# A change to a kernel

A Trainium2 kernel in raw Bass. Each change is traced through the code before it is run; then its result is given, and at the end why.

## The inputs

From the reference program:

~~~python
D_MODEL = 1024
BATCH = 1
SEQ = 512
DEPTH = 1
CHUNK = 64
Q_BLOCK = 128
N_MEM = 256
MIX_WIDTH = D_MODEL
FOX_WIDTH = MIX_WIDTH // 2
HGRN_WIDTH = MIX_WIDTH - FOX_WIDTH
FOX_HEAD_DIM = 64
FOX_HEADS = FOX_WIDTH // FOX_HEAD_DIM
HGRN_KEY_DIM = 128
HGRN_HEADS = HGRN_WIDTH // HGRN_KEY_DIM
HGRN_VAL_DIM = HGRN_WIDTH // HGRN_HEADS
X_HEADS = 4
X_HEAD_DIM = D_MODEL // X_HEADS
D_FF = 4 * D_MODEL
EPS = 1e-6
SPLITS = (FOX_WIDTH, FOX_WIDTH, FOX_WIDTH, FOX_HEADS, HGRN_WIDTH, HGRN_WIDTH, HGRN_WIDTH, HGRN_WIDTH)
IN_COLS = sum(SPLITS)
DEPTH_2 = 2
GRID_W = 64
POOL_WINDOWS = (2, 4, 8, 16)
N_POOL_GROUPS = 4
POOL_GROUP_DIM = D_MODEL // 8
POOL_DIM = N_POOL_GROUPS * POOL_GROUP_DIM
ATT_HEADS = 8
ATT_KV_HEADS = 2
ATT_HEAD_DIM = D_MODEL // 16
ATT_Q_DIM = ATT_HEADS * ATT_HEAD_DIM
ATT_KV_DIM = ATT_KV_HEADS * ATT_HEAD_DIM
ROPE_THETA = 10000.0
EVEN_IN_DIM = POOL_DIM + ATT_Q_DIM + 2 * ATT_KV_DIM
EVEN_MIX_DIM = POOL_DIM + ATT_Q_DIM
MLSTM_HEADS = 8
CONV_K = 5
def setup_inputs(seed=0):
    out = dict(first_inputs(seed))
    for name, value in second_inputs(seed + 1).items():
        if name != "x":
            out[name + "_2"] = value
    return out
def setup_inputs(seed=0):
    import zlib
    import numpy as np
    out = dict(_drawn_inputs(seed))
    spreads = {}
    factors = {'norm_mix_g': 3.332,
     'hgrn_lb_logits': 8.0,
     'hgrn_norm_g': 6.187,
     'norm_x_g': 8.0,
     'norm_mem_g': 8.0,
     'norm_ff_g': 2.985,
     'ev_b_pool_2': 6.106,
     'ev_q_gain_2': 8.0,
     'ev_k_gain_2': 8.0,
     'od_conv_b_2': 25.502}
    for name, (base, spread) in spreads.items():
        noise = np.random.default_rng([zlib.crc32(name.encode()), seed]).standard_normal(out[name].shape)
        drawn = base * np.exp(spread * noise) if base else spread * noise
        out[name] = __import__('jax').numpy.asarray(drawn.astype(out[name].dtype))
    for name, factor in factors.items():
        out[name] = (out[name] * factor).astype(out[name].dtype)
    return out
~~~

## The kernel

This version passes the check below. Parts that the changes do not touch are left out, as marked.

~~~python
from contextlib import ExitStack
import numpy as np
import concourse.bass as bass
from concourse import mybir
F32 = mybir.dt.float32
F32R = mybir.dt.float32r
BF16 = mybir.dt.bfloat16
U32 = mybir.dt.uint32
ALU = mybir.AluOpType
ACT = mybir.ActivationFunctionType
AX = mybir.AxisListType.X
P = 128
D = 1024
S = 512
KC = D // P
# ... lines 16 to 18 left out
UC = 256
FF1 = 4096
FF2 = 2816
FOX_H, FOX_D = 8, 64
# ... lines 23 to 32 left out
V_MIX, V_X, V_MEM, V_FF, V_FINAL, V_LB, V_HG, V_C, V_BPOOL, V_SPOOL, V_CW, V_CB, V_QG, V_KG = (
# ... lines 34 to 37 left out
    def add(w, k0, kc, c0, cols, blocks=2):
# ... lines 39 to 92 left out
UNITS, AT = plan()
N_UNITS = len(UNITS)
BLOCK0 = [sum(u[5] for u in UNITS[:n]) for n in range(N_UNITS + 1)]
BY_ACT = [u[0].startswith("ffn_w1") for u in UNITS for _ in range(u[5])]
TAKEN = [sum(not x for x in BY_ACT[:b]) for b in range(len(BY_ACT) + 1)]
SILUS = [sum(x for x in BY_ACT[:b]) for b in range(len(BY_ACT) + 1)]
FOX_UNIT = 7
FOX_FILL = (BLOCK0[FOX_UNIT], BLOCK0[AT["out"][0]])
# ... lines 101 to 104 left out
V_FILL = (BLOCK0[AT["od_in"][0] + 10], BLOCK0[AT["od_in"][0] + 13])
def bank(b):
    if FOX_FILL[0] <= b < FOX_FILL[1]:
        return 2 + b % 2
    return 4 + b % 2 if V_FILL[0] <= b < V_FILL[1] else b % 4
def last_in_bank(b):
# ... lines 111 to 117 stand in the diff
    _q += _count
ATT = {
    "fox": dict(heads=FOX_H, step0=0, pv0=0, pvh=1, q0=Q0["mix"], col0=0),
    "cross": dict(heads=X_H, step0=32, pv0=8, pvh=2, q0=Q0["x_att"], col0=0),
    "grid": dict(heads=GA_H, step0=48, pv0=16, pvh=1, q0=Q0["ev_mix"], col0=4),
}
NORMS = {n: i for i, n in enumerate(("mix", "x", "ff1", "ev", "ff2_0", "od", "ff2_1"))}
SQ0 = {n: 8 * (i - 1) + (8 if i > NORMS["ev"] else 0) for n, i in NORMS.items() if i}
# ... lines 126 to 139 left out
def ranges(name):
    starts = sorted(v[0] for v in AT.values())
    n = AT[name][0]
    return n, starts[starts.index(n) + 1]
# ... lines 144 to 152 left out
def bass_block_pair(nc, a, out):
# ... lines 154 to 161 left out
    raw = [place(f"raw{i}", [P, KC, UC], F32)[0] for i in range(2)]
    wH = [place(f"wH{i}", [P, KC, UC], F32R)[0] for i in range(2)]
    wL = [place(f"wL{i}", [P, KC, UC], F32R)[0] for i in range(2)]
    xT = place("xT", [P, KC, S], F32)[0]
    hnH, HN = place("hnH", [P, KC, S], F32R)
    hnL = place("hnL", [P, KC, S], F32R)[0]
    uH, UHOFF = place("uH", [P, KC, S], F32R)
    uL, ULOFF = place("uL", [P, KC, S], F32R)
# ... lines 170 to 172 left out
    cols = place("cols", [P, P], F32)[0]
# ... lines 174 to 177 left out
    T, TOFF = [], []
# ... lines 179 to 182 left out
    R, ROFF = [], []
# ... lines 184 to 192 left out
    ssum, SSOFF = place("ssum", [P, S], F32)
# ... lines 194 to 315 left out
    with ExitStack() as ctx:
        ps = [ctx.enter_context(nc.psum_tensor(f"ps{i}", [P, S], F32)) for i in range(8)]
        def sem(name):
            return ctx.enter_context(nc.semaphore(name))
        raw_in = [sem(f"raw_in{i}") for i in range(2)]
        w_hi, w_lo = sem("w_hi"), sem("w_lo")
        blk_done = sem("blk_done")
        blk_taken = sem("blk_taken")
        op_t, op_hi, op_lo = sem("op_t"), sem("op_hi"), sem("op_lo")
        sq_done, sq_added, sum_done, root_done, inv_done, bc_done = (
            sem("sq_done"), sem("sq_added"), sem("sum_done"), sem("root_done"), sem("inv_done"), sem("bc_done"))
# ... lines 327 to 332 stand in the diff
        sc_done, mx_done, ex_done, pn_done, tp_done, pt_done, pv_done = (
            sem("sc_done"), sem("mx_done"), sem("ex_done"), sem("pn_done"), sem("tp_done"), sem("pt_done"), sem("pv_done"))
        f_hi = sem("f_hi")
        f_l, f_rows, f_out, f_bc = sem("f_l"), sem("f_rows"), sem("f_out"), [sem(f"f_bc{i}") for i in range(2)]
        lvl_in = sem("lvl_in")
        h_act, h_fk, h_ln = sem("h_act"), sem("h_fk"), sem("h_ln")
        h_in, h_cast, h_lt, h_lh, h_ll, h_x = sem("h_in"), sem("h_cast"), sem("h_lt"), sem("h_lh"), sem("h_ll"), sem("h_x")
        h_e, h_q, h_k, h_pl, h_at = sem("h_e"), sem("h_q"), sem("h_k"), sem("h_pl"), sem("h_at")
        h_qb, h_kd, h_kt, h_kts, h_sp, h_st, h_o, h_os = (
            sem("h_qb"), sem("h_kd"), sem("h_kt"), sem("h_kts"), sem("h_sp"), sem("h_st"), sem("h_o"), sem("h_os"))
        h_sq, h_sum, h_rs, h_inv, h_bc = sem("h_sq"), sem("h_sum"), sem("h_rs"), sem("h_inv"), sem("h_bc")
        mem_in, m_root, m_n, m_tr, m_t = sem("mem_in"), sem("m_root"), sem("m_n"), sem("m_tr"), sem("m_t")
        ada_in = [sem(f"ada_in{i}") for i in range(ADA_RING)]
        ada_step = sem("ada_step")
        ada_acc, ada_mm, mod_done = sem("ada_acc"), sem("ada_mm"), sem("mod_done")
        relu_done, silu_done = sem("relu_done"), sem("silu_done")
        e_ms, e_root, e_inv = sem("e_ms"), sem("e_root"), sem("e_inv")
        e_bc = sem("e_bc")
        v_tr, v_row = sem("v_tr"), sem("v_row")
        ev_in, g_sq, g_sum, g_rs, g_n, g_rot, g_roped, g_dup, g_kd = (
            sem("ev_c_in"), sem("g_sq"), sem("g_sum"), sem("g_rs"), sem("g_n"), sem("g_rot"), sem("g_roped"), sem("g_dup"), sem("g_kd"))
        g_qh, g_ql, g_kl = sem("g_qh"), sem("g_ql"), sem("g_kl")
        p_done, p_mm = sem("p_done"), sem("p_mm")
        gain_in, c_pad, c_y, c_silu, o_sig = sem("gain_in"), sem("c_pad"), sem("c_y"), sem("c_silu"), sem("o_sig")
# ... lines 357 to 372 left out
        def _(sp):
            def load(n, value=None, src=None):
                w, k0, kc, c0, c, _ = UNITS[n]
                if n >= 2:
                    sp.wait_ge(w_lo, halves((n if value is None else value) - 1))
                if src is None:
                    src = weight_view(w)[:, k0:k0 + kc, c0:c0 + c]
                sp.dma_start(raw[n % 2][:, 0:kc, 0:c], src).then_inc(raw_in[n % 2], 16)
# ... lines 381 to 393 left out
            sp.wait_ge(f_rows, 1)
            sp.dma_start(frows, frow[0][:]).then_inc(f_out, 16)
            sp.wait_ge(f_out, 16)
            gates_everywhere(0)
            gates_everywhere(1)
            for h in range(2, FOX_H):
                load(FOX_UNIT + h)
                gates_everywhere(h)
            sp.wait_ge(mx_done, 3 * FOX_H)
            sp.dma_start(hraw[:], a["hsums"].rearrange("l s t -> s l t")).then_inc(h_in, 16)
            load(AT["out"][0])
            sp.wait_ge(h_cast, 1)
            sp.dma_start(lvl[:], a["levels"].rearrange("l s t -> s l t")).then_inc(lvl_in, 16)
            loads(AT["out"][0] + 1, AT["out"][0] + 4)
            sp.wait_ge(op_lo, Q0["mix"] + 8)
            for mb in range(2):
                sp.dma_start(mtok[:, mb, :], a["mem"][0, mb * P:(mb + 1) * P, :]).then_inc(mem_in, 16)
            loads(AT["out"][0] + 4, AT["ff1"][0])
            def load_ada(layer, i, m):
                group = ADA_GROUP[layer]
                sp.wait_ge(ada_acc, i * group + (24 * layer + m + 1))
                adav = a["ada_w_2"][layer].rearrange("(k p) n -> p k n", p=P)
                sp.dma_start(adaw[m % ADA_RING][:], adav[:, :, bass.ds(i * (group * UC) + m * UC, UC)]).then_inc(
                    ada_in[m % ADA_RING], 16)
# ... lines 418 to 424 stand in the diff
                    else:
                        load(n0 + u, i * 8 + (n0 + u), w2v[:, bass.ds(i * KC, KC), (u - 4) * UC:(u - 3) * UC])
                    load_ada(0, i, u)
            loads(n0 + 24, n0 + 32)
            loads(AT["ev_in"][0], AT["ev_out"][0])
            sp.wait_ge(mod_done, 5)
            sp.dma_start(cosb[:], a["rope"][0]).then_inc(ev_in, 16)
            sp.dma_start(sinb[:], a["rope"][1]).then_inc(ev_in, 16)
            sp.dma_start(wpool[:], a["ev_w_pool_2"][0].rearrange("g c d -> c g d")).then_inc(ev_in, 16)
            sp.dma_start(icnt[:], a["icount"].rearrange("(o g) t -> o g t", o=1).to_broadcast([P, 4, S])).then_inc(ev_in, 16)
            loads(AT["ev_out"][0], AT["ff2_0"][0])
            def gated_ffn(layer):
                n0 = AT[f"ff2_{layer}"][0]
                w1v, w3v, w2v = (weight_view(f"ffn_w{j}_2.{layer}") for j in (1, 3, 2))
                with sp.Fori(0, 2) as i:
# ... lines 440 to 448 left out
            sp.wait_ge(op_lo, Q0["ev_mix"] + 8)
# ... lines 450 to 474 left out
        def _(pool):
            def low(n, value=None):
                _, _, kc, _, c, _ = UNITS[n]
# ... lines 478 to 501 left out
            n0 = AT["ff1"][0]
# ... lines 503 to 515 left out
            for grp, w in enumerate(WINDOWS):
                pool.wait_ge(blk_taken, TAKEN[BLOCK0[AT["ev_in"][0]] + 7 + grp])
                src, half = pu[:, grp, :], 1
                for lev in range(grp + 1):
# ... lines 520 to 522 left out
                    dst = pw[lev % 2]
# ... lines 524 to 532 left out
            def gated_ffn(layer):
                n0 = AT[f"ff2_{layer}"][0]
# ... lines 535 to 576 left out
        def _(act):
# ... lines 578 to 582 left out
            def high(n, i=None, du=0, db=0):
                if n >= N_UNITS:
                    return
                _, _, kc, _, c, _ = UNITS[n]
                act.wait_ge(raw_in[n % 2], add(None if i is None else i * (8 * du), 16 * (n // 2 + 1)))
                if n >= 2:
                    act.wait_ge(blk_done, add(None if i is None else i * db, BLOCK0[n - 1]))
                nc.scalar.activation(wH[n % 2][:, 0:kc, 0:c], raw[n % 2][:, 0:kc, 0:c], ACT.Copy).then_inc(w_hi, 1)
            def squares(name, b, js, gain=None):
                for j in js:
                    act.wait_ge(blk_taken, TAKEN[b + j + 1])
                    for g in range(1 if gain is None else 2):
                        q = SQ0[name] + (j if gain is None else 2 * j + g)
                        local = q - SQ0[name]
                        if local >= 2:
                            act.wait_ge(sq_added, ADD0[name] + local - 1)
                        elif NORMS[name] >= 2:
# ... lines 600 to 612 stand in the diff
                nc.scalar.activation(root, ps[6][:, 0:4], ACT.Sqrt, bias=eps, scale=1.0 / D).then_inc(root_done, 1)
            def high_op(q, dstH, src, wait, bias=None):
                act.wait_ge(*wait)
                if bias is None:
                    nc.scalar.activation(dstH, src, ACT.Copy).then_inc(op_hi, 1)
# ... lines 618 to 629 stand in the diff
                c = ATT[kind]
                ns = c["heads"] * TB
                width = {"cross": M_MEM, "grid": S}[kind]
                late = 3 if kind == "grid" else 0
                for s in range(ns + 7 + late):
# ... lines 635 to 643 left out
                    if 0 <= t < ns:
# ... lines 645 to 649 left out
                        nc.scalar.activation(pT[h % 2][:, 0:nj, i * P:(i + 1) * P],
                                             ps[6 + (c["step0"] + t) % 2][:, 0:nj * P].rearrange("p (j t) -> p j t", j=nj),
                                             ACT.Copy).then_inc(pt_done, 1)
# ... lines 653 to 704 left out
            def decay(h, g):
# ... lines 706 to 713 left out
                if g < 8:
                    to = dd[h % 2][:, 4 * (g // 4):4 * (g // 4) + 4, g % 4 * P:(g % 4 + 1) * P]
                    src = ps[4 + (g + 1) % 2][:].rearrange("p (l t) -> p l t", l=4)
                else:
                    if h:
                        act.wait_ge(h_kd, h)
                    to, src = ed[:], ps[5][:]
# ... lines 721 to 757 left out
            def heads_high(x):
                o, scale = x % 4, FOX_D ** -0.5 if x < 4 else 1.0
# ... lines 760 to 809 left out
            nc.scalar.activation(mstat[:, 4:6], mstat[:, 0:2], ACT.Sqrt, bias=eps, scale=1.0 / D).then_inc(m_root, 1)
            high(n + 3)
            for half in range(2):
                squares("x", BLOCK0[n], range(2 * half, 2 * half + 2))
                if half:
                    high(n + 4)
                for j in range(4 * half, 4 * half + 4):
                    high_op(Q0["mem"] + j, memH[:, j, :], mT[j % 2][:], (m_t, j + 1))
            m = AT["xkv"][0]
            squares("x", BLOCK0[n], range(4, 6))
            high(m + 1)
            squares("x", BLOCK0[n], range(6, KC))
            nc.scalar.activation(warm, eps, ACT.Sqrt)
            n = AT["xkv"][0]
            high(n + 2)
            roots("x")
            for u in range(2, 8):
                high(n + u + 1)
                if u >= 4:
                    norm_high(Q0["x_norm"], 2 * (u - 4))
                    norm_high(Q0["x_norm"], 2 * (u - 4) + 1)
            for n in range(*ranges("xq")):
# ... lines 832 to 844 stand in the diff
                            act.wait_ge(blk_taken, i * 16 + (t0 + 2 * u + c - 1))
                            nc.scalar.activation(R[c][:], ps[(b0 + 2 * u + c) % 4][:], ACT.Relu).then_inc(relu_done, 1)
                    if not last:
                        high(n0 + u + 2, i, 8, 16)
                    elif u < 4:
                        high(n0 + u + 2, i, 8, 16)
# ... lines 851 to 858 stand in the diff
            roots("ev")
            act.wait_ge(e_ms, 1)
            nc.scalar.activation(root2, nt3, ACT.Sqrt).then_inc(e_root, 1)
            norm_highs(Q0["ev_norm"], lambda j: mod[:, j:j + 1], AT["ev_in"][0] + 1)
            n = AT["ev_in"][0]
            b = TAKEN[BLOCK0[n]]
            def head_norm_square(p):
                j = HEAD_ORDER[p]
                act.wait_ge(blk_taken, b + (p + 2 if p else 1))
                nc.scalar.activation(gs[:, j, :], evq[:, j, :], ACT.Square).then_inc(g_sq, 1)
            def head_norm_roots(ps_):
                for p in ps_:
                    act.wait_ge(g_sum, p + 1)
                    chain(nc.scalar.activation(gs[:, HEAD_ORDER[p], :], ps[SUM_BANK[p]][:], ACT.Ln, bias=eps, scale=1.0 / 64))
                for p in ps_:
                    nc.scalar.activation(gs[:, HEAD_ORDER[p], :], gs[:, HEAD_ORDER[p], :], ACT.Exp, scale=-0.5).then_inc(g_rs, 1)
            nc.scalar.preload_act_table_set("natural_log_exp_and_others")
            high(n + 2)
# ... lines 877 to 901 left out
            def gated_ffn(layer):
                name = f"ff2_{layer}"
                n0, b0 = AT[name]
                q0 = Q0[name + "_u"]
                t0, s0 = TAKEN[b0], SILUS[b0]
                def pair(p, i=None):
                    last = 0 if i is not None else 1
# ... lines 909 to 1018 left out
        def _(dve):
# ... lines 1020 to 1024 left out
            def norm_add(name, j, twice=False):
                for g in range(2 if twice else 1):
                    q = SQ0[name] + (2 * j + g if twice else j)
                    acc = (ssum, gsum)[g]
                    if j == 0 and g == 0:
                        dve.wait_ge(sum_done, NORMS[name] - 1)
                    dve.wait_ge(sq_done, q + 1)
                    if j == 0:
                        nc.vector.tensor_copy(acc[:], sq[q % 2][:]).then_inc(sq_added, 1)
# ... lines 1034 to 1047 stand in the diff
                return nc.vector.scalar_tensor_tensor(out=r, in0=t, scalar=1.5, in1=r, op0=ALU.add, op1=ALU.mult)
            def inverse_root(name):
                if NORMS[name]:
                    dve.wait_ge(root_done, NORMS[name] + 1)
                    dve.wait_ge(bc_done, NORMS[name])
                else:
                    dve.wait_ge(astep, TB)
                mean = (ps[6][:, 0:4] if NORMS[name] else msq, 1.0 / D)
                chain(nc.vector.tensor_scalar(nt1, *mean, EPS, ALU.mult, ALU.add))
                dve.wait_ge(root_done, NORMS[name] + 1)
                chain(nc.vector.reciprocal(rootinv, root))
                newton(rootinv, nt1, nt2).then_inc(inv_done, 1)
            def low_op(q, dstL, src, dstH, bias=None):
                dve.wait_ge(op_hi, q + 1)
                if bias is None:
                    nc.vector.tensor_tensor(dstL, src, dstH.bitcast(F32), ALU.subtract).then_inc(op_lo, 1)
# ... lines 1064 to 1073 stand in the diff
                    ins = nc.vector.scalar_tensor_tensor(out=T[(q0 + j) % 2][:], in0=xT[:, j, :], scalar=gain(j), in1=ps[bank][:],
                                                         op0=ALU.mult, op1=ALU.mult)
                    ins.then_inc(op_t, 1)
                    if j:
                        low(j - 1)
                    if j % 2:
# ... lines 1080 to 1088 stand in the diff
            def take(b, out_ap, in_ap, scale=None):
                dve.wait_ge(blk_done, b + 1)
                if scale is None:
                    nc.vector.tensor_copy(out_ap, in_ap).then_inc(blk_taken, 1)
                else:
                    nc.vector.tensor_scalar(out_ap, in_ap, scale, None, ALU.mult).then_inc(blk_taken, 1)
            def residual(b, j, gate=None, value=None):
                dve.wait_ge(blk_done, (b if value is None else value) + 1)
                if gate is None:
                    nc.vector.tensor_tensor(xT[:, j, :], ps[b % 4][:], xT[:, j, :], ALU.add).then_inc(blk_taken, 1)
                else:
                    nc.vector.scalar_tensor_tensor(out=xT[:, j, :], in0=ps[b % 4][:], scalar=gate(j), in1=xT[:, j, :],
                                                   op0=ALU.mult, op1=ALU.add).then_inc(blk_taken, 1)
            def attention(kind, beside={}):
# ... lines 1103 to 1156 left out
            for _ in normed_steps("mix", col(V_MIX), Q0["mix_norm"]):
# ... lines 1158 to 1175 left out
            for o in range(4):
                dve.wait_ge(f_hi, o + 1)
                for dst, half in ((qe[o][64:128, :], slice(0, 64)), (qd[o][0:64, :], slice(64, 128))):
                    high = (qe, qd)[half.start // 64][o][half, :]
# ... lines 1180 to 1324 left out
            steps_x = normed_steps("x", col(V_X), Q0["x_norm"])
            for u in range(8):
# ... lines 1327 to 1332 left out
                if u == 1:
                    inverse_root("x")
                if u >= 3:
                    next(steps_x)
            n, b = AT["xq"]
            for j in range(KC):
# ... lines 1339 to 1348 stand in the diff
                acc = adacc[m % 2][:]
                dve.wait_ge(ada_in[m % ADA_RING], i * (16 * group // ADA_RING) + 16 * (24 * layer // ADA_RING + m // ADA_RING + 1))
                dve.wait_ge(ada_mm, i * group + (24 * layer + m + 1))
                for k in range(KC):
                    if k == 0:
                        ins = nc.vector.tensor_scalar(acc, adaw[m % ADA_RING][:, 0, :], condc[:, 0:1], None, ALU.mult)
                    else:
                        dve.wait_ge(ada_step, i * (7 * group) + (7 * (24 * layer + m) + k))
# ... lines 1357 to 1362 stand in the diff
                at = bass.ds(i * n + 48 * layer, n)
                nc.vector.tensor_tensor(mod[:, at], ps[5][:, 0:n], adab[:, at], ALU.add).then_inc(mod_done, 1)
            def plus_one(layer):
                done = (4, 7)[layer]
                dve.wait_ge(mod_done, done)
# ... lines 1368 to 1373 stand in the diff
                    dve.wait_ge(relu_done, i * 8 + (2 * u + c + 1))
                    dve.wait_ge(op_lo, i * 8 + (q - 1))
                    nc.vector.scalar_tensor_tensor(out=T[q % 2][:], in0=ps[b % 4][:], scalar=0.0, in1=R[c][:],
                                                   op0=ALU.max, op1=ALU.mult).then_inc(blk_taken, 1)
# ... lines 1378 to 1394 stand in the diff
            for u in range(4):
                hidden(u, 3)
            residual_and_sums(b0 + 56, "ev", None, True)
            def mcol(t, layer, part):
                return lambda j: t[:, layer * 48 + part * 8 + j:layer * 48 + part * 8 + j + 1]
            dve.wait_ge(root_done, NORMS["ev"] + 1)
            dve.wait_ge(bc_done, NORMS["ev"])
# ... lines 1402 to 1407 left out
            dve.wait_ge(inv_done, NORMS["ev"] + 1)
# ... lines 1409 to 1411 left out
            for _ in normed_steps("ev", lambda j: gm[:, j:j + 1], Q0["ev_norm"], mcol(mod, 0, 0), 5):
# ... lines 1413 to 1424 left out
            def head_gain(p):
                j = HEAD_ORDER[p]
                dve.wait_ge(g_rs, p + 1)
                gain = small[:, 148:149] if j < 4 else cols[:, V_KG:V_KG + 1]
# ... lines 1429 to 1483 left out
            def gated_ffn(layer):
                name = f"ff2_{layer}"
                n0, b0 = AT[name]
                q0 = Q0[name + "_u"]
                def pair(p, i=None):
                    last = 0 if i is not None else 1
# ... lines 1490 to 1594 left out
            def heads_out(h, d):
# ... lines 1596 to 1603 left out
                for i in range(TB):
                    num = ps[6 + i // 2][:, (i % 2) * 129:(i % 2) * 129 + ML_V]
                    dst = hs[:, i, h * P:(h + 1) * P]
# ... lines 1607 to 1668 left out
        def _(pe):
# ... lines 1670 to 1687 left out
            def feature_unit(n, xh, xl, tokens=S, need=None, i=None, du=0, dt=0, ds=0, beside=None, between=None, whole=False):
                units, taken, silus = (None,) * 3 if i is None else (i * du, i * dt, i * ds)
                unit_ready(n, units)
                kc = UNITS[n][2]
                blocks = range(UNITS[n][5])
                def chunk(c, k):
                    cs = slice(c * P, (c + 1) * P)
                    ins = parts(ps[(BLOCK0[n] + c) % 4][:, 0:tokens], (wH[n % 2][:, k, cs], wL[n % 2][:, k, cs]),
                                (xh[:, k, :], xl[:, k, :]), k == 0, k == kc - 1)
                    if k == kc - 1:
                        ins.then_inc(blk_done, 1)
                if need is None:
                    for c in blocks:
                        if c and between is not None:
                            between()
                        bank_free(BLOCK0[n] + c, taken, silus)
                        for k in range(kc):
                            if c == 0 and k == kc // 2:
                                unit_whole(n, units)
                            chunk(c, k)
                else:
                    for c in blocks:
                        bank_free(BLOCK0[n] + c, taken, silus)
                    for k in range(kc):
                        if beside is not None:
                            beside(k)
                        pe.wait_ge(op_lo if whole else op_hi, need(k))
                        if k == kc // 2:
                            unit_whole(n, units)
                        for c in blocks:
                            cs = slice(c * P, (c + 1) * P)
                            for w in (wH, wL):
                                nc.tensor.matmul(ps[(BLOCK0[n] + c) % 4][:, 0:tokens], w[n % 2][:, k, cs], xh[:, k, :],
                                                 start=w is wH and k == 0, stop=False)
                        pe.wait_ge(op_lo, need(k))
                        for c in blocks:
                            cs = slice(c * P, (c + 1) * P)
                            ins = nc.tensor.matmul(ps[(BLOCK0[n] + c) % 4][:, 0:tokens], wH[n % 2][:, k, cs], xl[:, k, :],
                                                   start=False, stop=k == kc - 1)
                            if k == kc - 1:
                                ins.then_inc(blk_done, 1)
# ... lines 1729 to 1744 left out
            def norm_sum(name, twice=False):
                n = 2 if twice else 1
                pe.wait_ge(sq_added, ADD0[name] + 7 * n)
                for x in range(TB * n):
                    nc.tensor.matmul(ps[6][:, x:x + 1], (ssum, gsum)[x // TB][:, x % TB * P:(x % TB + 1) * P], ones[:, 0:1],
                                     start=x == 0, stop=False)
                for x in range(TB * n):
                    if x % TB == 0:
                        pe.wait_ge(sq_done, SQ0[name] + 7 * n + x // TB + 1)
                    last = sq[(SQ0[name] + 7 * n + x // TB) % 2]
                    ins = nc.tensor.matmul(ps[6][:, x:x + 1], last[:, x % TB * P:(x % TB + 1) * P], ones[:, 0:1],
                                           start=False, stop=x == TB * n - 1)
                ins.then_inc(sum_done, 1)
# ... lines 1758 to 1761 left out
            def norm_broadcast(name):
                pe.wait_ge(inv_done, NORMS[name] + 1)
                broadcast(rootinv, 4).then_inc(bc_done, 1)
            def norm(name):
                norm_sum(name)
                norm_broadcast(name)
            def chunks_of(q0):
                return lambda k: q0 + k + 1
            def all_chunks_of(q0):
                return lambda k: q0 + KC
            def attention(kind):
# ... lines 1773 to 1776 left out
                def scores(g, h, i):
                    hp, blk, ts = (h % 2) * 64, h // 2, slice(i * P, (i + 1) * P)
                    dst = ps[4 + g % 2]
# ... lines 1780 to 1859 left out
            def recurrence_units():
                for u in range(FOX_UNIT, AT["out"][0]):
                    unit_ready(u)
                    unit_whole(u)
                    for c in range(2):
                        b = BLOCK0[u] + c
                        bank_free(b)
                        for k in range(2 * KC if u >= FOX_UNIT + 6 else KC):
                            w = wH[u % 2], wL[u % 2]
                            if u >= FOX_UNIT + 6:
# ... lines 1870 to 1874 left out
                                last = end and pos == 1
                            else:
# ... lines 1877 to 1879 left out
                                end, last = k in (KC // 2 - 1, KC - 1), k == KC - 1
# ... lines 1881 to 1884 left out
            def fox_attention():
                ns = FOX_H * TB
                beside = recurrence_units()
                pe.wait_ge(blk_taken, TAKEN[FOX_FILL[0]])
                for s in range(ns + 4):
                    if s < ns:
# ... lines 1891 to 1894 left out
                        dst = ps[4 + s % 2]
# ... lines 1896 to 1923 left out
            def decays(h, x):
# ... lines 1925 to 1936 left out
                dst = ps[4 + (x + 1) % 2]
# ... lines 1938 to 2034 left out
            def memory_transposes(half):
                pe.wait_ge(m_n, 2)
                for j in range(4 * half, 4 * half + 4):
                    if j >= 4:
                        pe.wait_ge(op_lo, Q0["mem"] + j - 3)
# ... lines 2040 to 2044 left out
            for u in range(1, 4):
                if u == 1:
                    output_chunks(1, range(KC // 2, KC))
                else:
                    feature_unit(n + u, uH, uL, between=lambda: memory_transposes(u - 2))
            n = AT["xkv"][0]
            for u in range(8):
                if u < 4:
                    feature_unit(n + u, memH, memL, M_MEM, need=chunks_of(Q0["mem"]) if u == 0 else None)
                else:
                    token_unit(n + u, memH, memL, ((0,), (1,)))
                if u == 1:
                    norm_sum("x")
                if u == 2:
                    norm_broadcast("x")
# ... lines 2060 to 2069 stand in the diff
                if m == 0:
                    pe.wait_ge(mod_done, i + (1, 5)[layer])
# ... lines 2072 to 2094 stand in the diff
            pe.wait_ge(e_inv, 1)
            broadcast(msq, 5).then_inc(bc_done, 1)
            pe.wait_ge(inv_done, NORMS["ev"] + 1)
            broadcast(rootinv, 4).then_inc(e_bc, 1)
# ... lines 2099 to 2140 left out
            def gated_ffn(layer):
                name = f"ff2_{layer}"
                n0, b0 = AT[name]
                q0 = Q0[name + "_u"]
                with pe.Fori(0, 2) as i:
                    for u in range(12):
                        inside = sums_inside(1, i, u, u == 8) if layer == 0 else {}
# ... lines 2148 to 2201 left out
            def out_rows(h, d):
# ... lines 2203 to 2207 left out
                for i in range(TB):
                    dst = ps[6 + i // 2][:, (i % 2) * 129:(i % 2) * 129 + 129]
                    js = range(0, i + 1) if d == 0 else range(i, TB)
# ... lines 2211 to 2238 left out
            beside = values_beside()
# ... lines 2240 to 2257 left out
            for u, n in enumerate(range(*ranges("od_out"))):
                feature_unit(n, uH, uL, need=chunks_of(Q0["od_mix"]) if u == 0 else None,
                             beside=transposes_beside if u == 0 else None)
# ... lines 2261 to 2327 left out
~~~

## The check

Each version is built for the chip and then run in the instruction-level simulator with its race detector on. The run must end, and the outputs must be finite and agree with the reference within bounds. A version can fail by a data race, a semaphore race, a deadlock, NaN or inf, wrong values, a read of memory that it has not written, or a refusal by the build. The simulator fills memory that was never written with NaN and refuses most reads of bytes that still belong to an earlier tile. The race detector takes semaphore waits and drains, with what follows from them, as order. Queue order serves between TensorE's matmuls and transposes, except in the row-tile case below; on another engine it does not order a compute instruction's write after an earlier compute instruction's read, whatever the distance. It also counts as data races, when nothing orders them, two engines on one PSUM bank and 32-partition quadrant, reads included; two matmuls from different row tiles of one tiling mode into one bank and quadrant; and two Pool instructions in which different Q7 cores both read or both write the same 16 partitions, the cores being counted from each operand's start partition. A wait on an engine's compute instruction covers its earlier compute instructions. Most reads of SBUF or PSUM bytes last written under another tensor's name are refused, padding included.

## Change 1, to the kernel above

~~~diff
--- before.py
+++ after.py
@@ -111,7 +111,7 @@
     return b - 2 if FOX_FILL[0] <= b < FOX_FILL[1] or V_FILL[0] + 2 <= b < V_FILL[1] else b - 4
 Q0 = {}
 _q = 0
-for _name, _count in (("mix_norm", 8), ("mix", 8), ("mem", 8), ("x_norm", 8), ("x_att", 8), ("ff1_norm", 8),
+for _name, _count in (("mix_norm", 8), ("mix", 8), ("mem", 8), ("x_norm", 8), ("x_att", 8), ("ff1_raw", 8), ("ff1_norm", 8),
                       ("ff1_u", 32), ("ev_norm", 8), ("ev_mix", 8), ("ff2_0_norm", 8), ("ff2_0_u", 22),
                       ("od_norm", 8), ("od_mix", 8), ("ff2_1_norm", 8), ("ff2_1_u", 22)):
     Q0[_name] = _q
@@ -327,6 +327,7 @@
         cst_in, csts_in, x_in, vec_in, vec_tr, vec_cols = sem("cst_in"), sem("csts_in"), [sem(f"x_in{i}") for i in range(TB)], sem("vec_in"), sem("vec_tr"), sem("vec_cols")
         x_tr, x_cols, x_last = sem("x_tr"), sem("x_cols"), sem("x_last")
         setup, setup_d = sem("setup"), sem("setup_d")
+        bc_copied = sem("bc_copied")
         dstep = sem("dstep")
         astep = sem("astep")
         gstep = sem("gstep")
@@ -418,7 +419,13 @@
             n0 = AT["ff1"][0]
             w1v, w2v = weight_view("w1"), weight_view("w2")
             sp.wait_ge(op_lo, Q0["x_att"] + 8)
-            with sp.Fori(0, 3) as i:
+            load_ada(0, 0, 0)
+            load_ada(0, 0, 1)
+            for u in range(8):
+                load(n0 + u)
+                if u < 6:
+                    load_ada(0, 0, u + 2)
+            with sp.Fori(1, 3) as i:
                 for u in range(8):
                     if u < 4:
                         load(n0 + u, i * 8 + (n0 + u), w1v[:, :, bass.ds(i * D + u * UC, UC)])
@@ -600,13 +607,26 @@
                             act.wait_ge(sum_done, NORMS[name] - 1)
                         scale = gain(j) if g else 1.0
                         nc.scalar.activation(sq[q % 2][:], xT[:, j, :], ACT.Square, scale=scale).then_inc(sq_done, 1)
-            def highs_and_squares(n, name, b, first=0, gain=None):
+            def highs_and_squares(n, name, b, first=0, gain=None, raw=None):
+                def raw_highs(js):
+                    if raw is not None:
+                        q0, dst, scale = raw
+                        for j in js:
+                            nc.scalar.activation(dst[:, j, :], xT[:, j, :], ACT.Identity, scale=scale(j)).then_inc(op_hi, 1)
                 for u in range(first, 4):
                     high(n + u + 1)
                     if u:
                         squares(name, b, (2 * u - 2, 2 * u - 1), gain)
+                        raw_highs((2 * u - 2, 2 * u - 1))
                 nc.scalar.activation(warm, eps, ACT.Sqrt)
-                squares(name, b, (6, 7), gain)
+                if raw is None:
+                    squares(name, b, (6, 7), gain)
+                else:
+                    squares(name, b, (6,), gain)
+                    raw_highs((6,))
+                    squares(name, b, (7,), gain)
+                    raw_highs((7,))
+                    high(n + 5)
             def roots(name):
                 act.wait_ge(sum_done, NORMS[name])
                 act.wait_ge(inv_done, NORMS[name])
@@ -618,12 +638,12 @@
                 else:
                     nc.scalar.activation(dstH, src, ACT.Identity, bias=bias).then_inc(op_hi, 1)
             tq = [0]
-            def norm_high(q0, j, shift=None):
+            def norm_high(q0, j, shift=None, to=hnH):
                 tq[0] += 1
-                high_op(q0 + j, hnH[:, j, :], T[(q0 + j) % 2][:], (op_t, tq[0]), None if shift is None else shift(j))
-            def norm_highs(q0, shift=None, unit=None):
+                high_op(q0 + j, to[:, j, :], T[(q0 + j) % 2][:], (op_t, tq[0]), None if shift is None else shift(j))
+            def norm_highs(q0, shift=None, unit=None, to=hnH):
                 for j in range(KC):
-                    norm_high(q0, j, shift)
+                    norm_high(q0, j, shift, to)
                     if j == 1 and unit is not None:
                         high(unit)
             def attention(kind, beside={}):
@@ -832,13 +852,24 @@
                 high(n + 1)
             attention("cross")
             n = AT["xo"][0]
-            highs_and_squares(n, "ff1", BLOCK0[n])
+            highs_and_squares(n, "ff1", BLOCK0[n], raw=(Q0["ff1_raw"], hnH, lambda j: cols[:, V_FF + j:V_FF + j + 1]))
             roots("ff1")
-            norm_highs(Q0["ff1_norm"], unit=AT["ff1"][0] + 1)
+            act.wait_ge(bc_done, NORMS["ff1"] + 1)
+            nc.scalar.activation(ssum[:], ps[4][:], ACT.Copy).then_inc(bc_copied, 1)
+            norm_highs(Q0["ff1_norm"], to=uH)
             n0, b0, q0 = AT["ff1"][0], AT["ff1"][1], Q0["ff1_u"]
             t0 = TAKEN[b0]
-            def squared_relu(i, last=False):
-                for u in range(8):
+            def first_unit():
+                high(n0 + 2)
+                for c in range(2):
+                    act.wait_ge(blk_taken, t0 + c + 1)
+                    act.wait_ge(op_lo, Q0["ff1_norm"] + KC)
+                    nc.scalar.activation(T[(q0 + c) % 2][:], R[c][:], ACT.Square).then_inc(relu_done, 1)
+                for c in range(2):
+                    act.wait_ge(relu_done, c + 1)
+                    nc.scalar.activation(hnH[:, c, :], T[(q0 + c) % 2][:], ACT.Copy).then_inc(op_hi, 1)
+            def squared_relu(i, last=False, first=0):
+                for u in range(first, 8):
                     if u < 4:
                         for c in range(2):
                             act.wait_ge(blk_done, i * 16 + (b0 + 2 * u + c + 1))
@@ -851,8 +882,10 @@
                     if u < 4:
                         for c in range(2):
                             act.wait_ge(blk_taken, i * 16 + (t0 + 2 * u + c + 1))
-                            nc.scalar.activation(uH[:, 2 * u + c, :], T[(q0 + c) % 2][:], ACT.Copy).then_inc(op_hi, 1)
-            with act.Fori(0, 3) as i:
+                            nc.scalar.activation(hnH[:, 2 * u + c, :], T[(q0 + c) % 2][:], ACT.Copy).then_inc(op_hi, 1)
+            first_unit()
+            squared_relu(0, first=1)
+            with act.Fori(1, 3) as i:
                 squared_relu(i)
             squared_relu(3, True)
             highs_and_squares(n0 + 28, "ev", b0 + 56, 1, lambda j: cols[:, V_FINAL + j:V_FINAL + j + 1])
@@ -1034,14 +1067,26 @@
                     else:
                         dve.wait_ge(sq_added, ADD0[name] + q - SQ0[name])
                         nc.vector.tensor_tensor(acc[:], acc[:], sq[q % 2][:], ALU.add).then_inc(sq_added, 1)
-            def residual_and_sums(b, name, gate=None, twice=False):
+            def residual_and_sums(b, name, gate=None, twice=False, raw=None, beside={}):
+                def raw_low(j):
+                    if raw is not None:
+                        q0, dstH, dstL, scale = raw
+                        dve.wait_ge(op_hi, q0 + j + 1)
+                        nc.vector.scalar_tensor_tensor(out=dstL[:, j, :], in0=xT[:, j, :], scalar=scale(j),
+                                                       in1=dstH[:, j, :].bitcast(F32), op0=ALU.mult, op1=ALU.subtract).then_inc(op_lo, 1)
                 for j in range(KC):
+                    if j in beside:
+                        beside[j]()
                     residual(b + j, j, gate)
                     if j in (2, 4, 6):
                         norm_add(name, j - 2, twice)
                         norm_add(name, j - 1, twice)
+                        raw_low(j - 2)
+                        raw_low(j - 1)
                     if j == KC - 2:
                         norm_add(name, KC - 2, twice)
+                        raw_low(KC - 2)
+                raw_low(KC - 1)
             def newton(r, mean, t):
                 chain(nc.vector.tensor_tensor(t, r, r, ALU.mult))
                 chain(nc.vector.scalar_tensor_tensor(out=t, in0=mean, scalar=-0.5, in1=t, op0=ALU.mult, op1=ALU.mult))
@@ -1064,10 +1109,10 @@
                 else:
                     nc.vector.scalar_tensor_tensor(out=dstL, in0=src, scalar=bias, in1=dstH.bitcast(F32),
                                                    op0=ALU.add, op1=ALU.subtract).then_inc(op_lo, 1)
-            def normed_steps(name, gain, q0, shift=None, bank=4):
+            def normed_steps(name, gain, q0, shift=None, bank=4, to=(hnH, hnL)):
                 dve.wait_ge(bc_done, NORMS[name] + 1)
                 def low(j):
-                    low_op(q0 + j, hnL[:, j, :], T[(q0 + j) % 2][:], hnH[:, j, :], None if shift is None else shift(j))
+                    low_op(q0 + j, to[1][:, j, :], T[(q0 + j) % 2][:], to[0][:, j, :], None if shift is None else shift(j))
                 for j in range(KC):
                     if q0 + j >= 2:
                         dve.wait_ge(op_lo, q0 + j - 1)
@@ -1080,9 +1125,9 @@
                         yield
                 low(KC - 1)
                 yield
-            def normed(name, gain, q0, shift=None, bank=4):
+            def normed(name, gain, q0, shift=None, bank=4, to=(hnH, hnL)):
                 inverse_root(name)
-                for _ in normed_steps(name, gain, q0, shift, bank):
+                for _ in normed_steps(name, gain, q0, shift, bank, to):
                     pass
             def col(c0):
                 return lambda j: cols[:, c0 + j:c0 + j + 1]
@@ -1339,10 +1384,6 @@
                 take(b + j, xq[:, j, :], ps[(b + j) % 4][:], 1.0 / 16)
             attention("cross")
             n, b = AT["xo"]
-            residual_and_sums(b, "ff1")
-            normed("ff1", col(V_FF), Q0["ff1_norm"])
-            n0, b0 = AT["ff1"]
-            q0 = Q0["ff1_u"]
             dve.wait_ge(setup, 1)
             def conditioning(layer, i, m):
                 group = ADA_GROUP[layer]
@@ -1357,6 +1398,11 @@
                         ins = nc.vector.scalar_tensor_tensor(out=acc, in0=adaw[m % ADA_RING][:, k, :], scalar=condc[:, k:k + 1],
                                                              in1=acc, op0=ALU.mult, op1=ALU.add)
                     ins.then_inc(ada_acc if k == KC - 1 else ada_step, 1)
+            residual_and_sums(b, "ff1", raw=(Q0["ff1_raw"], hnH, hnL, col(V_FF)),
+                              beside={0: lambda: conditioning(0, 0, 0), 4: lambda: conditioning(0, 0, 1)})
+            normed("ff1", col(V_FF), Q0["ff1_norm"], to=(uH, uL))
+            n0, b0 = AT["ff1"]
+            q0 = Q0["ff1_u"]
             def modulations(layer, i):
                 n = 2 * ADA_GROUP[layer]
                 dve.wait_ge(ada_mm, i * (n // 2) + (24 * layer + n // 2 + 2))
@@ -1368,6 +1414,16 @@
                 half = slice(48 * layer, 48 * layer + 48)
                 nc.vector.tensor_scalar(modp[:, half], mod[:, half], 1.0, None, ALU.add).then_inc(mod_done, 1)
                 dve.wait_ge(mod_done, done + 1)
+            def first_unit():
+                dve.wait_ge(bc_copied, 1)
+                for c in range(2):
+                    dve.wait_ge(blk_done, b0 + c + 1)
+                    nc.vector.scalar_tensor_tensor(out=R[c][:], in0=ps[(b0 + c) % 4][:], scalar=0.0, in1=ssum[:],
+                                                   op0=ALU.max, op1=ALU.mult).then_inc(blk_taken, 1)
+                for c in range(2):
+                    dve.wait_ge(op_hi, q0 + c + 1)
+                    nc.vector.tensor_tensor(hnL[:, c, :], T[(q0 + c) % 2][:], hnH[:, c, :].bitcast(F32),
+                                            ALU.subtract).then_inc(op_lo, 1)
             def hidden(u, i):
                 for c in range(2):
                     b, q = b0 + 2 * u + c, q0 + 2 * u + c
@@ -1378,17 +1434,28 @@
                 for c in range(2):
                     q = q0 + 2 * u + c
                     dve.wait_ge(op_hi, i * 8 + (q + 1))
-                    nc.vector.tensor_tensor(uL[:, 2 * u + c, :], T[q % 2][:], uH[:, 2 * u + c, :].bitcast(F32),
+                    nc.vector.tensor_tensor(hnL[:, 2 * u + c, :], T[q % 2][:], hnH[:, 2 * u + c, :].bitcast(F32),
                                             ALU.subtract).then_inc(op_lo, 1)
-            with dve.Fori(0, 3) as i:
+            def back(u, i):
+                for c in range(2):
+                    b = b0 + 2 * u + c
+                    residual(b, 2 * (u - 4) + c, None, i * 16 + b)
+            first_unit()
+            for u in range(1, 4):
+                hidden(u, 0)
+                conditioning(0, 0, u + 1)
+            for u in range(4, 8):
+                if u < 7:
+                    conditioning(0, 0, u + 1)
+                back(u, 0)
+            modulations(0, 0)
+            with dve.Fori(1, 3) as i:
                 for u in range(8):
                     conditioning(0, i, u)
                     if u < 4:
                         hidden(u, i)
                     else:
-                        for c in range(2):
-                            b = b0 + 2 * u + c
-                            residual(b, 2 * (u - 4) + c, None, i * 16 + b)
+                        back(u, i)
                 modulations(0, i)
             plus_one(0)
             chain(nc.vector.tensor_tensor(gm, modp[:, 8:16], cols[:, V_FINAL:V_FINAL + 8], ALU.mult))
@@ -2060,10 +2127,6 @@
             for u, n in enumerate(range(*ranges("xq"))):
                 feature_unit(n, hnH, hnL, need=chunks_of(Q0["x_norm"]) if u == 0 else None)
             attention("cross")
-            for u, n in enumerate(range(*ranges("xo"))):
-                feature_unit(n, uH, uL, need=all_chunks_of(Q0["x_att"]) if u == 0 else None, whole=True)
-            norm("ff1")
-            n0, b0 = AT["ff1"]
             def conditioning_sums(layer, i, m):
                 group = ADA_GROUP[layer]
                 pe.wait_ge(ada_acc, i * group + (24 * layer + m + 1 + ADA_RING))
@@ -2072,23 +2135,34 @@
                 nc.tensor.matmul(ps[5][:, 2 * m:2 * m + 1], adacc[m % 2][:, 0:P], ones[:, 0:1], start=True, stop=True)
                 nc.tensor.matmul(ps[5][:, 2 * m + 1:2 * m + 2], adacc[m % 2][:, P:UC], ones[:, 0:1],
                                  start=True, stop=True).then_inc(ada_mm, 1)
+            for u, n in enumerate(range(*ranges("xo"))):
+                feature_unit(n, uH, uL, need=all_chunks_of(Q0["x_att"]) if u == 0 else None, whole=True,
+                             between=(lambda: conditioning_sums(0, 0, u - 2)) if u >= 2 else None)
+            n0, b0 = AT["ff1"]
+            def norm_beside(name):
+                return lambda k: norm_sum(name) if k == 2 else norm_broadcast(name) if k == 4 else None
             def sums_inside(layer, i, u, chunkwise):
                 if u == 0:
                     return {}
                 if chunkwise:
                     return {"beside": lambda k: conditioning_sums(layer, i, u - 1) if k == KC // 2 else None}
                 return {"between": lambda: conditioning_sums(layer, i, u - 1)}
-            def squared_relu(i, last=False):
+            def squared_relu(i, last=False, first=False):
                 for u in range(8):
-                    inside = {} if last else sums_inside(0, i, u, u == 4)
-                    if u < 4:
-                        feature_unit(n0 + u, hnH, hnL, need=chunks_of(Q0["ff1_norm"]) if u == 0 else None, i=i, du=8, dt=16, **inside)
+                    inside = {} if last or first and u < 3 else sums_inside(0, i, u, u == 4)
+                    if first and u == 0:
+                        feature_unit(n0, hnH, hnL, need=chunks_of(Q0["ff1_raw"]), beside=norm_beside("ff1"))
+                    elif first and u == 1:
+                        feature_unit(n0 + 1, uH, uL, need=chunks_of(Q0["ff1_norm"]), beside=None)
+                    elif u < 4:
+                        feature_unit(n0 + u, uH, uL, i=i, du=8, dt=16, **inside)
                     else:
-                        feature_unit(n0 + u, uH, uL, need=(lambda k: i * 8 + (Q0["ff1_u"] + k + 1)) if u == 4 else None,
+                        feature_unit(n0 + u, hnH, hnL, need=(lambda k: i * 8 + (Q0["ff1_u"] + k + 1)) if u == 4 else None,
                                      i=i, du=8, dt=16, **inside)
                 if not last:
                     conditioning_sums(0, i, 7)
-            with pe.Fori(0, 3) as i:
+            squared_relu(0, first=True)
+            with pe.Fori(1, 3) as i:
                 squared_relu(i)
             squared_relu(3, True)
             norm_sum("ev", True)
~~~

### Trace

1. The diff in order:
 - Q0 gains `ff1_raw` (8 entries), so `ff1_norm` and everything after it move up by 8.
 - New semaphore `bc_copied`.
 - SP: trip 0 of ff1 is peeled, with `load_ada` running two ahead. The Fori becomes 1..3.
 - ACT: raw highs xT*V_FF into hnH. ps[4] is copied into ssum, and the normed chunks go to uH. A peeled `first_unit` uses R, T and hnH.
 - DVE: `raw_low` into hnL, conditioning 0 and 1 inside the xo residuals, the normed pair uH/uL. `first_unit` reads ssum and writes R, then `back`.
 - PE: conditioning sums inside xo, and ff1 unit 0 on hnH/hnL with the norm sum and broadcast at k=2 and k=4. Later w1 units read uH/uL, and w2 units read hnH/hnL.

2. Operand counters. The ACT increments of `op_hi` run x_att 8, ff1_raw 8, ff1_norm 8, then ff1_u, and DVE `op_lo` follows the same order. `raw_low(j)` waits for `q0 + j + 1`, which is raw high j. T parity is unchanged because 8 is even. In ff1 `tq` counts the `norm_high` calls and `op_t` the normed steps, so the two stay equal. No skew appears.

3. Is xT ready for the raw highs? `squares` waits for `blk_taken` at b+j+1 before the raw high of the same j. hnH was last read by the xq units, before the attention and xo work. `raw_low` reads hnH after `op_hi`. These accesses are ordered.

4. xo on PE and DVE, by hand. `conditioning(0,0,0)` precedes residual 0 and needs `ada_mm` >= 1; `conditioning(0,0,1)` precedes residual 4 and needs 2. The waits elsewhere (`n // 2 + 2`) are consistent with two preset counts. PE unit 2 runs sums 0 between its blocks and unit 3 runs sums 1. Neither blocks a residual that its own producer awaits. The lambda is called while u still holds its value. This closes.

5. First ff1 unit on PE. At k=2 `norm_sum` needs `sq_done` for chunk 7, which ACT issues before `roots("ff1")`. At k=4 `norm_broadcast` needs `inv_done` >= NORMS+1, which DVE gives after `raw_low(7)` and `root_done`. ACT's `high(n + 5)` before `roots` waits only for the xo blocks and a load. There is no cycle. The accumulating blocks are in banks b%4, the sums in ps[6] and the broadcast in ps[4].

6. After the broadcast, `broadcast(rootinv, 4).then_inc(bc_done, 1)` is awaited by two engines. ACT has `act.wait_ge(bc_done, NORMS["ff1"] + 1)` and then `nc.scalar.activation(ssum[:], ps[4][:], ACT.Copy).then_inc(bc_copied, 1)`. DVE has `dve.wait_ge(bc_done, NORMS[name] + 1)` in `normed_steps`, and then `scalar_tensor_tensor(... in1=ps[bank][:] ...)` with bank=4. Both read ps[4] on all four quadrants. Does anything order the two reads?
 - ACT to DVE: `bc_copied` is awaited only in DVE `first_unit`, after all eight normed steps.
 - DVE j=0 waits only for `op_lo` at q0-1, the seventh raw low, which precedes the broadcast. Its read is therefore unordered with ACT's copy.
 - DVE j=1 waits for `op_lo` at q0, also a raw low. It too reads ps[4] before any `low`. Only `low(0)`, issued after the j=1 instruction, waits for `op_hi` at q0+1, which follows the copy on ACT.
 - DVE to ACT: the first `op_t` wait is in `norm_high`, behind the copy in ACT's queue, so it does not hold the copy back.
 The lines of `normed_steps` from `dve.wait_ge(op_lo, q0 + j - 1)` to the read are consecutive, so no unseen wait stands between them. The Trainium skill's PSUM page says that a ScalarE read and a VectorE read in the same bank and quadrant collide, reads against reads included. The check counts such a pair as a data race. The suspicion holds.

7. ssum otherwise. PE reads it in `norm_sum` before the broadcast, so ACT's overwrite is behind `bc_done`. DVE reads it after `bc_copied`. The later ev `tensor_copy` comes after ACT has consumed `blk_taken` and DVE has consumed `relu_done`. These are ordered.

8. R and T in `first_unit`. R[c] is written by DVE with `blk_taken` t0+1 and t0+2, and ACT squares it after that. ACT's next Relu into R comes after its own waits for `relu_done` 1 and 2. T is rewritten after `op_lo` reaches ff1_norm+8. hnH[:, 0:2] is rewritten after both blocks are done. `hidden(1, 0)` waits for `relu_done` 3 and 4, which matches two earlier increments. The result relu(h)*r, squared, equals the former value.

9. SP against ACT, trip 0. `load_ada(0,0,4)` stands before `load(n0+3)` and needs `ada_acc` >= 5. ACT issues `high(n0+3)` before the unit 1 copies that `hidden(1, 0)` needs, and conditioning 2 follows `hidden(1, 0)`. With ADA_RING of 4 only conditioning 0 is needed. With 2, conditioning 2 would be needed and a cycle would close. The line defining ADA_RING is left out, so this stays undecided. It would in any case be met later than step 6.

10. Weighing. The deadlock in step 9 depends on an unseen constant and lies after the broadcast. The pair in step 6 is unordered on every schedule, is released by the same `bc_done`, and comes first. The forecast is a data race on bank ps[4] between ACT's copy into ssum and the first DVE normed steps of ff1.

Verdict before the run: it fails with a data race (chance of passing: 5 in 100).

### Result

The version failed with a data race.

~~~text
PsumBankConflict: PSUM bank conflict (core 0): DVE READ(ps4) and the earlier Activation READ(ps4) both use PSUM bank 4, partitions 0-31, and nothing orders them: the earlier instruction is Activation instruction #315 and engine DVE is only synchronized with Activation instructions through #314.
Prior Instruction I-2372 : ACT Activation wait:S[bc_done]>=3 out=[dt.float32@ssum_74_set:[[512, 128], [1, 512]]] in=[dt.float32@ps4_set:[[512, 128], [1, 512]], 0, 1, 0] func=ActivationFunctionType.Copy  update:S[bc_copied]++1
Current Instruction I-4921 : DVE TensorScalarPtr wait:S[op_lo]>=47 out=[dt.float32@T0_68_set:[[512, 128], [1, 512]]] in=[dt.float32@xT_55_set:[[4096, 128], [1, 512]], dt.float32@cols_63_set+24:[[128, 128], [1, 1]], dt.float32@ps4_set:[[512, 128], [1, 512]]] op0=AluOpType.mult reverse0=False op1=AluOpType.mult reverse1=False apply_transpose=False is_tensor_scalar_addr=False is_scalar_tensor_tensor=True is_tensor_tensor_scan=False negate_second_output=False  update:S[op_t]++1
Prior Instruction Traceback:
  File
~~~

## Trying a fix

Step 6 found it: `bc_done` >= 3 releases ACT #315, the `ps4` copy, while DVE's first ff1 read waits for `op_lo` >= 47 (48 + 0 - 1), the seventh raw low. DVE knows ACT only through #314. Awaiting `bc_copied` before the normed reads orders all eight.

~~~diff
--- before.py
+++ after.py
@@ -1112,4 +1112,6 @@
             def normed_steps(name, gain, q0, shift=None, bank=4, to=(hnH, hnL)):
                 dve.wait_ge(bc_done, NORMS[name] + 1)
+                if name == "ff1":
+                    dve.wait_ge(bc_copied, 1)
                 def low(j):
                     low_op(q0 + j, to[1][:, j, :], T[(q0 + j) % 2][:], to[0][:, j, :], None if shift is None else shift(j))
~~~

The copy increments `bc_copied` on completion, so every DVE read of `ps[4]` in ff1 follows it. No cycle arises: the copy needs the broadcast, which needs `inv_done`, already given by DVE. The count is one, and the wait in `first_unit` stays harmless. The remaining risk is a second fault in the peeled trip, above all where `adacc`, `adaw` or the ring size rest on left-out lines; the printed orders there hold. Chance of passing: 76 in 100.

The patched version passed the check.

The run confirms that awaiting `bc_copied` ahead of the normed reads removes the conflict and that the peeled trip holds nothing else the check refuses; the patched version was not run on a chip. The patch cures the fault. It orders only the reads of the first two normed steps anew, which the rule does not let overlap the copy; the later ones already followed `low(0)`. ACT's copy could instead stand after `norm_highs`, whose last `op_t` wait covers all eight reads; that order was not run.

## Why change 1 failed

The deciding rule is the check's and that of the Trainium skill's PSUM page: two engines on one bank and quadrant conflict, reads included. Before the change DVE alone read the ff1 broadcast, behind its wait on `bc_done`, so no second reader had to be ordered. By that page a chip would be harmed too if the reads overlapped: `PSUM_COLLISION`, status 1004, and mostly wrong data for the readers. That was not run.

The trace in hindsight. The forecast was right, and step 6, which holds, decided it: the same pair, the same bank, and the first normed step as the DVE party.

Step 4 rested on preset `ada_mm` counts in left-out lines, and step 9 on the unprinted ADA_RING. The patched version keeps the load order of step 9, so its pass settles that doubt: no deadlock there in the simulator.

To carry over. When a change adds an access, even a read, by a second engine to a PSUM bank and quadrant, check that the waits order it, before or after, against each of the other engine's accesses there. A wait on an increment does not put behind that increment anything that the waiting engine issued before the wait.
